# A change to a kernel

A Trainium2 kernel in Tile. Each change is traced through the code before it is run; then its result is given, and at the end why.

## The inputs

From the reference program:

~~~python
D_MODEL = 1024
BATCH = 1
SEQ = 512
DEPTH = 2
HEAD_DIM = 64
ATTN_GROUPS = ((128, 1), (512, 4), (2048, 16))
N_GROUPS = len(ATTN_GROUPS)
HEADS_PER_GROUP = 6
N_ATTN_HEADS = N_GROUPS * HEADS_PER_GROUP
ATTN_WIDTH = N_ATTN_HEADS * HEAD_DIM
ATTN_OUT_WIDTH = HEADS_PER_GROUP * HEAD_DIM
NUM_BUCKETS = 32
MAX_DISTANCE = 2048
RET_HEADS = 4
RET_QK_DIM = 256
RET_V_DIM = 2 * RET_QK_DIM
RET_QK_WIDTH = RET_HEADS * RET_QK_DIM
RET_V_WIDTH = RET_HEADS * RET_V_DIM
RET_CHUNK = 128
ROPE_BASE = 10000.0
D_FF = -(-8 * D_MODEL // (3 * 256)) * 256
ALPHA = (2 * DEPTH) ** 0.25
BETA = (8 * DEPTH) ** -0.25
LN_EPS = 1e-5
GN_EPS = 1e-5
SPLIT_SIZES = (ATTN_WIDTH, ATTN_WIDTH, ATTN_WIDTH,
               RET_QK_WIDTH, RET_QK_WIDTH, RET_V_WIDTH, RET_V_WIDTH,
               D_MODEL, D_MODEL)
IN_COLS = sum(SPLIT_SIZES)
SPLIT_POINTS = tuple(int(v) for v in np.cumsum(SPLIT_SIZES)[:-1])
kernel_name = "hybrid_dilated_attn_retention_deepnorm"
def setup_inputs(seed: int = 0) -> dict:
    key = jax.random.key(seed)
    ks = jax.random.split(key, 14)
    f32 = jnp.float32
    def nrm(k, shape, scale):
        return jax.random.normal(k, shape, f32) * scale
    return {
        "x": nrm(ks[0], (BATCH, SEQ, D_MODEL), 1.0),
        "rel_bias": nrm(ks[1], (NUM_BUCKETS, N_ATTN_HEADS), 0.2),
        "w_in": nrm(ks[2], (DEPTH, D_MODEL, IN_COLS), D_MODEL ** -0.5),
        "b_in": nrm(ks[3], (DEPTH, IN_COLS), 0.02),
        "w_attn_proj": nrm(ks[4], (DEPTH, ATTN_OUT_WIDTH, D_MODEL), BETA * ATTN_OUT_WIDTH ** -0.5),
        "w_ret_proj": nrm(ks[5], (DEPTH, RET_V_WIDTH, D_MODEL), BETA * RET_V_WIDTH ** -0.5),
        "w_out": nrm(ks[6], (DEPTH, D_MODEL, D_MODEL), BETA * D_MODEL ** -0.5),
        "ln1_g": 1.0 + nrm(ks[7], (DEPTH, D_MODEL), 0.02),
        "ln1_b": nrm(ks[8], (DEPTH, D_MODEL), 0.02),
        "w_ffn_gate": nrm(ks[9], (DEPTH, D_MODEL, D_FF), D_MODEL ** -0.5),
        "w_ffn_up": nrm(ks[10], (DEPTH, D_MODEL, D_FF), D_MODEL ** -0.5),
        "w_ffn_down": nrm(ks[11], (DEPTH, D_FF, D_MODEL), BETA * D_FF ** -0.5),
        "ln2_g": 1.0 + nrm(ks[12], (DEPTH, D_MODEL), 0.02),
        "ln2_b": nrm(ks[13], (DEPTH, D_MODEL), 0.02),
    }
def setup_inputs(seed=0):
    import zlib
    import numpy as np
    out = dict(_drawn_inputs(seed))
    spreads = {}
    factors = {'rel_bias': 8.0, 'b_in': 8.0}
    for name, (base, spread) in spreads.items():
        noise = np.random.default_rng([zlib.crc32(name.encode()), seed]).standard_normal(out[name].shape)
        drawn = base * np.exp(spread * noise) if base else spread * noise
        out[name] = __import__('jax').numpy.asarray(drawn.astype(out[name].dtype))
    for name, factor in factors.items():
        out[name] = (out[name] * factor).astype(out[name].dtype)
    return out
~~~

## The kernel

This version passes the check below. Parts that the changes do not touch are left out, as marked.

~~~python
import math
from collections import deque
from contextlib import ExitStack
import numpy as np
import concourse.bass as bass
import concourse.tile as tile
from concourse import mybir
from concourse._compat import with_exitstack
F32 = mybir.dt.float32
F32R = mybir.dt.float32r
I32 = mybir.dt.int32
AF = mybir.ActivationFunctionType
ALU = mybir.AluOpType
PSUM = bass.MemoryType.PSUM
DRAM = bass.MemoryType.DRAM
P = 128
S = 512
D = 1024
KD = D // P
NI = S // P
DEPTH = 2
HD = 64
HPG = 6
NG = 3
GW = HPG * HD
AW = NG * GW
NB = 32
MAXD = 2048
RH = 4
RQ = 256
RV = 512
FF = 2816
COLS = 11648
C_QA, C_KA, C_VA = 0, AW, 2 * AW
C_QR = 3 * AW
C_KR = C_QR + RH * RQ
C_VR = C_KR + RH * RQ
C_GR = C_VR + RH * RV
C_GA = C_GR + RH * RV
C_GB = C_GA + D
# ... lines 41 to 45 left out
BK = 32
FPARTS = ((0, 8), (8, 16), (16, 22))
HB = {"A11": 0, "A12": 1, "A22": 2, "S2": 3, "S3": 4, "S4": 5, "S1": 6}
@with_exitstack
def hybrid_kernel(ctx, tc, x, rel_bias, w_in, b_in, w_attn_proj, w_ret_proj, w_out,
                  ln1_g, ln1_b, w_ffn_gate, w_ffn_up, w_ffn_down, ln2_g, ln2_b,
                  c_cos, c_sin, c_dec, c_hot, c_id, out):
    nc = tc.nc
    pe, act, dve, pool = nc.tensor, nc.scalar, nc.vector, nc.gpsimd
    keep = ctx.enter_context(tc.tile_pool(name="keep", bufs=1))
    wp = ctx.enter_context(tc.tile_pool(name="wp", bufs=4))
    wk = ctx.enter_context(tc.tile_pool(name="wk", bufs=6))
    sm = ctx.enter_context(tc.tile_pool(name="sm", bufs=4, side="right"))
    rawp = ctx.enter_context(tc.tile_pool(name="rawp", bufs=8, side="right"))
    drp = ctx.enter_context(tc.tile_pool(name="drp", bufs=1, space=DRAM))
# ... lines 61 to 67 stand in the diff
    xl = keep.tile([P, KD, S], F32R, name="xl")
    xs = keep.tile([P, 4, 2, 4, 256], F32R, name="xs")
    dve.memset(mhalf, -0.5)
    def stage(name, bufs=1, side="left"):
        return tc.tile_pool(name=name, bufs=bufs, side=side, reuse_waits="tile")
    def mm(ps, a, b, start, stop):
        pe.matmul(ps, lhsT=a, rhs=b, start=start, stop=stop, skip_group_check=True)
    def mm3(ps, ah, al, bh, bl, start, stop):
        mm(ps, ah, bh, start, False)
        mm(ps, ah, bl, False, False)
        mm(ps, al, bh, False, stop)
    def psum(name="px"):
        return psm.tile([P, S], F32, tag="mm", name=name)
    def hilo(src, hi, lo):
        act.copy(out=hi, in_=src)
        dve.tensor_tensor(out=lo, in0=src, in1=hi.bitcast(F32), op=ALU.subtract)
    def raw(name="raw"):
        return rawp.tile([P, 1024], F32, tag="raw", name=name)
    def work(name):
        return wk.tile([P, S], F32, tag="w2", name=name)
    def rows(w):
        return w.rearrange("(k p) c -> p k c", p=P)
    def view(t, a, b):
        return t[:, :a * b].rearrange("p (a b) -> p a b", a=a)
    def load(src, a, b):
        v = view(raw(), a, b)
        for v_, s_ in pieces(v, src):
            nc.sync.dma_start(v_, s_)
        return v
# ... lines 97 to 101 left out
    def unit(v):
        a, b = v.shape[1], v.shape[2]
        h = view(wp.tile([P, 1024], F32R, tag="whi", name="whi"), a, b)
        l = view(wp.tile([P, 1024], F32R, tag="wlo", name="wlo"), a, b)
        hilo(v, h, l)
        return h, l
# ... lines 108 to 122 left out
        for _ in range(3):
# ... lines 124 to 127 left out
    side, rate, credit, awaited = deque(), [1.0], [0.0], [0] * NI
    def tick(us):
        if side:
            credit[0] += rate[0] * us
            while side and credit[0] >= 1.0:
                credit[0] -= 1.0
                side.popleft()()
    def pace(us):
        rate[0], credit[0] = len(side) / us, 0.0
    def drain():
        while side:
            side.popleft()()
    def nothing():
        pass
    def need(*tiles):
        while any(awaited[i] for i in tiles):
            side.popleft()()
    STEP = 0.68
    def to_xT(src, i, cp, late=None):
# ... lines 147 to 165 left out
        (a11, a12), (a21, a22) = cp
# ... lines 167 to 176 left out
        for hf in range(2):
# ... lines 178 to 187 left out
        out_ = [tuple(view(wp.tile([P, 1024], F32R, tag=t, name=t), 4, 256) for t in ("whi", "wlo")) for _ in vs]
        parts = [(hf, slice(q * P, (q + 1) * P), cc) for q, cc in enumerate((c, c2)) for hf in range(2)]
        for hf, cs, cc in parts:
# ... lines 191 to 197 left out
        cs = slice(q * P, (q + 1) * P)
# ... lines 199 to 201 left out
        ps = psum("ps")
# ... lines 203 to 208 left out
        pss = [psum("ps") for _ in tiles]
# ... lines 210 to 218 left out
    def xstat(units, n, st, evict, token_outer=False, toks=range(NI)):
        ks = [(u, kk) for u in units for kk in range(u[0].shape[1])]
# ... lines 221 to 234 left out
    def tail_units(raws):
        out_ = []
        for j, r in enumerate(raws):
            v = xs[:, j].rearrange("p h k t -> p h (k t)").rearrange("p h (a b) -> p h a b", a=2)
            hilo(r, v[:, 0], v[:, 1])
            out_.append((v[:, 0], v[:, 1]))
        return out_
    ORDER = ((1, "A11", "B11"), (2, "A12", "B21"), (5, "S1", "P1"), (3, "S4", "B22"),
             (6, "S2", "P2"), (7, "S3", "P3"), (4, "A22", "P4"))
    CHAIN = {1: "A", 6: "A", 7: "A", 4: "A", 2: "X", 5: "C", 3: "C"}
    FIRST = (1, 2, 5)
    WIDE = tuple(ORDER[i] for i in (0, 2, 4, 1, 5, 3, 6))
    WIDE1 = tuple(ORDER[i] for i in (0, 1, 2, 4, 3, 5, 6))
    class Right:
        def __init__(self, src, shapes, order=ORDER, loads=("B11", "B21", "P1", "P3", "B22"), adds=True):
            self.src, self.shapes, self.order, self.loads, self.adds, self.t = src, shapes, order, loads, adds, {}
        def load(self, *names):
            for n in names:
                if (n, 0) in self.t:
                    continue
                for u, (a, b) in enumerate(self.shapes):
                    r = self.t[n, u] = load(self.src({"P1": "B11", "P3": "B12"}.get(n, n), u), a, b)
                    if n in ("P1", "P3"):
                        pool.dma_start(r, self.src({"P1": "B12", "P3": "B22"}[n], u), accum_op=ALU.add)
# ... lines 259 to 262 left out
                h = view(wp.tile([P, 1024], F32R, tag="whi", name="whi"), a, b)
# ... lines 264 to 282 left out
                    dve.tensor_tensor(out=r, in0=r, in1=self.t["B22" if n == "P2" else "B21", u], op=ALU.add)
# ... lines 284 to 291 left out
    def pair_right(w1, w2, c, order=WIDE):
        def src(b, u):
            k = 4 if b[1] == "2" else 0
            return (w2 if b[2] == "2" else w1)[:, k:k + 4, c:c + 256]
        return Right(src, [(4, 256)], order, ("B11", "P1", "B22", "P3", "B21"))
    def x_left(an, j, ts_):
# ... lines 298 to 304 left out
    def tall(right, n, left, ev, bias_=None):
        ps = {}
        for (i, an, bn), units in zip(ORDER, right.operands()):
            ks = [(u, k) for u in units for k in range(u[0].shape[1])]
            c = CHAIN[i]
            for a in range(2):
# ... lines 311 to 317 left out
                ts_ = slice(a * P, (a + 1) * P)
                for j, ((h, l), k) in enumerate(ks):
                    p_ = ps[c, a]
                    ah, al = left(an, j, ts_)
# ... lines 322 to 330 left out
    def wide(right, left, ev):
        ps = {}
        for (i, an, bn), ((h, l),) in zip(right.order, right.operands()):
            c = CHAIN[i]
            if i in FIRST:
                ps[c] = psum("ps")
            for q in range(2):
                cs = slice(q * P, (q + 1) * P)
                for k in range(4):
                    ah, al = left(an, k, slice(0, 256))
                    mm3(ps[c][:, q * 256:(q + 1) * 256], h[:, k, cs], l[:, k, cs], ah, al,
                        i in FIRST and q == 0 and k == 0, k == 3)
                    tick(STEP / 2)
            ev(i, ps[c])
    def run(g):
        for _ in g:
            pass
    def halves(w, k0, nk, c1, c2, n):
        def src(b, u):
            k = k0 + (sum(nk) if b[1] == "2" else 0) + sum(nk[:u])
            c = c1 if b[2] == "1" else c2
            return w[:, k:k + nk[u], c:c + n]
# ... lines 353 to 370 stand in the diff
            e = slice(BK, 2 * BK)
            dve.tensor_tensor(out=bh[e], in0=r[e], in1=bh[e].bitcast(F32), op=ALU.subtract)
        return make
    def biased(right, n, row, left, right_done):
        sn = {}
        def ev(i, a, ps):
            if i in (1, 5, 6):
                sn[i, a] = work("sn")[:, :n]
                act.copy(out=sn[i, a], in_=ps)
            elif i == 2:
                left(a, ps, sn[1, a])
            elif i == 3:
                dve.tensor_tensor(out=sn[6, a], in0=ps, in1=sn[6, a], op=ALU.subtract)
                right_done(a, sn[6, a])
            elif i == 7:
                dve.tensor_tensor(out=sn[5, a], in0=sn[5, a], in1=ps, op=ALU.subtract)
                right_done(2 + a, sn[5, a])
            elif i == 4:
                left(2 + a, ps, None)
        return tall(right, n, x_left, ev, row)
    bias_d = drp.tile([HPG, L0 + 2 * L1], F32, name="bias_d")
# ... lines 392 to 398 stand in the diff
        dve.memset(tab[NB:NB + 1], NEG)
        pool.dma_start(tab[:NB], rel_bias)
        parts = ((0, 0, L0), (1, L0, L1), (2, L0 + L1, L1))
        for g, o, n in parts:
            pool.dma_start(hots[g][:NB + 1, :n], c_hot[:, o:o + n])
        def one(g, o, n):
            hot = hots[g]
            px = psum()
            mm(px[:HPG, :n], tab[:, g * HPG:(g + 1) * HPG], hot[:NB + 1, :n], True, True)
            bv = work("bv")
            dve.tensor_copy(bv[:HPG, :n], px[:HPG, :n])
            pool.dma_start(bias_d[:, o:o + n], bv[:HPG, :n])
        ops = [lambda a=a: one(*a) for a in parts]
# ... lines 412 to 417 left out
    def attention_pair(hp, qk, v, yp, bias, yaT):
# ... lines 419 to 443 left out
        def turn(i):
            pxs, ss, j0 = wrk[i]
            for od in range(2):
                j1 = j0 if od == 0 else 0
                px = pxs[od].rearrange("p (h c) -> p h c", h=2)
                for hh in range(2):
                    for j in range(j1, 2):
                        pe.transpose(px[:, hh, j * P:(j + 1) * P], ss[od][:, hh, j * P:(j + 1) * P], ident)
                act.copy(out=ss[od][:, :, j1 * P:], in_=px[:, :, j1 * P:])
            latest["sT"] = ss[1]
        def values(i):
            pxs, sTs, j0 = wrk.pop(i)
            px = pxs[0]
            for od in range(2):
                j1 = j0 if od == 0 else 0
                vs = (v[i - 1][:, 0] if i else None, v[i][:, 0]) if od == 0 else (v[i][:, 1], v[i][:, 2])
                for j in range(j1, 2):
                    for hh in range(2):
                        cs = slice(hh * HD, (hh + 1) * HD)
# ... lines 463 to 500 left out
        def turn_weights(od):
            px = weights[od] = psum()
            for i in range(NI):
                pe.transpose(px[:, i * P:(i + 1) * P], wide_[od][:, i * P:(i + 1) * P], ident)
        def combine(od):
# ... lines 506 to 508 left out
            else:
                dve.tensor_tensor(out=yo, in0=yo, in1=weights[od], op=ALU.mult)
                yr = yaT[:, hp].rearrange("p (l r) -> p r l", r=4)
# ... lines 512 to 521 left out
    VB = 288
    NQ = AW // P
    bTs, bQs = [], []
    for ly in range(DEPTH):
        bQs.append(sm.tile([P, NQ], F32, tag="bQ", name="bQ", bufs=2))
        bTs.append(sm.tile([P, COLS // P], F32, tag="bT", name="bT", bufs=2))
    def bias_cols(ly, braw):
        n = COLS // P
        px = psum()
        pe.transpose(px[:, :n], braw, ident[:n, :n])
        dve.tensor_copy(bTs[ly], px[:, :n])
        act.mul(out=bQs[ly], in_=px[:, C_QA // P:C_QA // P + NQ], mul=HD ** -0.5)
    def layer(ly, cp):
        w_l = rows(w_in[ly])
        b_l = b_in[ly]
        bT = bTs[ly]
        def bcol(c):
# ... lines 539 to 545 stand in the diff
        cos = csp.tile([P, S], F32, name="cos")
        sin = csp.tile([P, S], F32, name="sin")
        def slot(name="op", dt=F32R):
            return opp.tile([P, 2, S], dt, tag="op", name=name)
        def turned(t, ts_, hi, lo):
            n = t.shape[2]
            s = view(work("rs"), 2, n)
            cs, sn_ = (a[:, ts_].unsqueeze(1).to_broadcast([P, 2, n]) for a in (cos, sin))
            dve.tensor_tensor(out=s, in0=t, in1=sn_, op=ALU.mult)
            dve.tensor_tensor(out=t, in0=t, in1=cs, op=ALU.mult)
            dve.tensor_tensor(out=t[:, 0], in0=t[:, 0], in1=s[:, 1], op=ALU.subtract)
            dve.tensor_tensor(out=t[:, 1], in0=t[:, 1], in1=s[:, 0], op=ALU.add)
            hilo(t, hi[:, :, ts_], lo[:, :, ts_])
        def rotary(h):
            cq, ck = C_QR + h * RQ, C_KR + h * RQ
            for n_ in "qk":
# ... lines 562 to 568 left out
            def ev(i, ps):
                p2 = ps.rearrange("p (q t) -> p q t", q=2)
# ... lines 571 to 586 left out
        def ret_values_gates(h):
# ... lines 588 to 591 left out
            def left(i, ps, s):
                if s is not None:
                    dve.tensor_tensor(out=s, in0=ps, in1=s, op=ALU.add)
                vr[i] = slot("vr")
                hilo(ps if s is None else s, vr[i][:, 0], vr[i][:, 1])
# ... lines 597 to 599 left out
        with stage("attn") as ap_, stage("attw", 4) as aw:
# ... lines 601 to 622 left out
                def put(v, j, half):
                    for e, (hp, g) in enumerate(pairs):
                        bs = (bQs[ly], bT)[j]
                        c = (0, C_KA // P)[j] + (g * GW + hp * P) // P
                        o_, i_ = qk[hp, g][:, j], v[:, e]
                        if g:
                            o_ = o_.rearrange("p (r l) -> p r l", r=4)[:, :, half * 64:half * 64 + 64]
                            i_ = i_.rearrange("p (l r) -> p r l", r=4)
                        else:
                            o_ = o_[:, half * 256:half * 256 + 256]
                        act.activation(out=o_, in_=i_, func=AF.Identity, bias=bs[:, c:c + 1], scale=(HD ** -0.5, 1.0)[j])
# ... lines 634 to 650 left out
            if ly == 0:
# ... lines 652 to 661 left out
                parts = [[tuple(view(wp.tile([P, 1024], F32R, tag=t, name=t), 4, 256) for t in ("whi", "wlo"))
                          for hf in range(2)] for g in range(2)]
# ... lines 664 to 678 left out
                vecs = bias_vectors([aw.tile([P, S], F32, tag="bias", name="hot") for _ in range(NG)])
# ... lines 680 to 683 left out
                pss = [psum("ps") for _ in tiles]
# ... lines 685 to 692 left out
                def copies():
                    for f in late:
                        f()
                    late.clear()
# ... lines 697 to 714 left out
                drain()
# ... lines 716 to 722 left out
            if ly:
                pss = wstat_halves([(us, j) for us in us0 for j in range(2)])
                drain()
# ... lines 726 to 731 left out
            for t in range(2):
                c1, c2 = C_VA + t * VB, C_VA + (2 + t) * VB
                def put(i, s, c):
                    nc.sync.dma_start(v_d[i * P:(i + 1) * P, c - C_VA:c - C_VA + VB], s)
                def left(i, ps, s, c1=c1):
                    if s is None:
                        s = work("sn")[:, :VB]
                        act.copy(out=s, in_=ps)
                    else:
                        dve.tensor_tensor(out=s, in0=ps, in1=s, op=ALU.add)
                    put(i, s, c1)
                run(biased(halves(w_l, 0, (2, 2), c1, c2, VB), VB, va_row(ly, t),
                           left, lambda i, s, c2=c2: put(i, s, c2)))
            drain()
# ... lines 746 to 748 left out
                    b = aw.tile([P, 2, 2 * P], F32, tag="bias", name="bias")
# ... lines 750 to 766 left out
            bias, tail = {}, []
            load_bias(0)
            for hp in range(HPG // 2):
# ... lines 770 to 776 left out
                if hp == 1:
                    us = qk_units(2, 2)
                    qk_slot(2, 2)
                    qk_put(2, 2, 0, wstat(us, 0))
                drain()
                ops, t_ = attention_pair(hp, [qk[hp, g] for g in range(NG)], load_v(hp), outputs_last if hp == HPG // 2 - 1 else outputs_, bias, yaT)
# ... lines 783 to 787 left out
                for at, f in zip((31, 30, 28, 22, 20, 18, 13, 12, 3), reversed(tail)):
                    ops.insert(at, f)
                side.extend([nothing] * (3, 3, 8)[hp] + ops)
                tail = t_
                pace(25 if hp < 2 else 32)
            n = [nothing]
            side.extend(n * 3 + tail[:1] + n * 8 + tail[1:3] + n * 2 + tail[3:4] + n * 2 + tail[4:5] + n + tail[5:6])
            pace(42)
            rotary(0)
            vg = ret_values_gates(0)
# ... lines 798 to 804 stand in the diff
                heads[h]["p"] = [rp.tile([P, 2, S - j * P], F32R, tag=f"p{j}", name="pj") for j in range(NI)]
                def one(j):
                    n = S - j * P
                    ps = psum()[:, :n]
                    for d in range(2):
                        (kh, kl), (qh, ql) = ([t_[:, d] for t_ in heads[h][n_]] for n_ in "kq")
                        ks = slice(j * P, (j + 1) * P)
                        mm3(ps, kh[:, ks], kl[:, ks], qh[:, j * P:], ql[:, j * P:], d == 0, d == 1)
                    t = work("pt")
                    dve.tensor_tensor(out=t[:, :n], in0=ps, in1=dec[:, :n], op=ALU.mult)
                    sl = heads[h]["p"][j]
                    hilo(t[:, :n], sl[:, 0], sl[:, 1])
                return [lambda j=j: one(j) for j in range(NI)]
            def ret_outputs(h):
                ys = {}
                mv = sm.tile([P, NI, 2], F32, tag="mv4", name="mv", bufs=2)
                def one(i):
# ... lines 822 to 829 left out
                    y = ys[i] = rp.tile([P, RV], F32, tag="yb", name="yb", bufs=4)
# ... lines 831 to 835 left out
                def turn(i):
                    px = psum()
                    for t in range(NI):
                        pe.transpose(px[:, t * P:(t + 1) * P], ys[i][:, t * P:(t + 1) * P], ident)
                    o_ = work("yt")
                    act.copy(out=o_, in_=px)
                    act.dma_start(y_d[h * RV:(h + 1) * RV, i * P:(i + 1) * P].rearrange("(t p) s -> p t s", p=P),
                                  o_.rearrange("p (t s) -> p t s", t=NI))
# ... lines 844 to 848 left out
            for h in range(RH):
                if h:
                    side.extend(ops)
                    pace(18)
                    rotary(h)
                    drain()
                    vg = ret_values_gates(h)
                    side.extend(turns)
                ops = ret_scores(h)
                if h:
                    side.extend([nothing] + ops)
                else:
                    side.extend([nothing] + ops + tail[6:7] + [nothing] * 2 + tail[7:8] + [nothing] + tail[8:] + [nothing])
                pace(15 if h == 0 else 32)
                run(vg)
                drain()
                ops, turns = ret_outputs(h)
# ... lines 866 to 939 stand in the diff
            lnp[:] = [t[:, n * D:(n + 1) * D] for n in range(2)]
# ... lines 941 to 947 stand in the diff
            rs = rstd_of(mv[:, 1:2])
            dve.scalar_tensor_tensor(out=xi, in0=xi, scalar=mv[:, 0:1], in1=g_, op0=ALU.subtract, op1=ALU.mult)
            n = D if dst is None else D // 2
            for c in range(0, D, n):
                o_ = xi[:, c:c + n]
                dve.scalar_tensor_tensor(out=o_, in0=o_, scalar=rs, in1=b_[:, c:c + n], op0=ALU.mult, op1=ALU.add)
# ... lines 954 to 1010 stand in the diff
        cp = []
        def h_put(o_, v, c, step):
            e = c + step * (v.shape[1] - 1) + 1
            hilo(v, o_[:, c:e:step, 0], o_[:, c:e:step, 1])
        def h_sums(o_, a11, a12, a21, a22):
            h_put(o_, a22.unsqueeze(1), HB["A22"], 1)
            dve.tensor_tensor(out=a22, in0=a21, in1=a22, op=ALU.subtract)
            dve.tensor_tensor(out=a21, in0=a11, in1=a21, op=ALU.subtract)
            dve.tensor_tensor(out=a11, in0=a22, in1=a11, op=ALU.subtract)
            dve.tensor_tensor(out=a12, in0=a11, in1=a12, op=ALU.add)
        def ffn_plain(f, o_):
            ug, uu = pair_units(wg_l, f * P), pair_units(wu_l, f * P)
            pgs = wstat_halves([(u, e) for u in (ug, uu) for e in range(2)])
            drain()
            side.extend(x_sums(xc))
            pace(8)
            ts = []
# ... lines 1028 to 1037 left out
        def ffn_pair(f, o_, sums):
            sn = {}
            def ev(i, ps):
                p2 = ps.rearrange("p (q t) -> p q t", q=2)
# ... lines 1042 to 1055 left out
                elif i == 4:
                    v, v0 = sn[5], sn[6]
                    dve.tensor_tensor(out=v, in0=v, in1=p2, op=ALU.mult)
                    if sums:
                        h_sums(o_, v0[:, 0], v0[:, 1], v[:, 0], v[:, 1])
                        h_put(o_, v, HB["S3"], 2)
                        h_put(o_, v0, HB["S2"], 2)
                    else:
                        h_put(o_, v, 2, 1)
            wide(pair_right(wu_l, wg_l, f * P, WIDE1 if f == 2 else WIDE), x_left, ev)
        def down_blocks(f0, f1, ht, first):
            nk = (2,) * ((f1 - f0) // 4)
            def src(b, u):
                k = f0 + (b[1] == "2") + 4 * u
                c = (b[2] == "2") * 512
                return wd_l[:, k:k + 3:2, c:c + 512]
            def left(an, j, ts_):
# ... lines 1073 to 1079 stand in the diff
                    dve.tensor_tensor(out=o_, in0=o_, in1=v, op=op)
            def ev(i, a, ps):
                v = ps
                if i in (5, 6, 7):
                    v = work("sn")
                    act.copy(out=v, in_=ps)
                if i in (1, 2):
                    add(a, 0, v, i == 1)
                elif i == 4:
                    add(2 + a, 0, v, True)
                elif i == 5:
                    add(2 + a, 1, v, True)
                elif i == 7:
                    add(2 + a, 1, v, False, ALU.subtract)
                elif i == 6:
# ... lines 1095 to 1098 left out
        for part, (f0, f1) in enumerate(FPARTS):
            last = part == len(FPARTS) - 1
            ht = []
            for f in range(f0, f1, 2):
                ht.append(fo.tile([P, 7, 2, 256], F32R, tag="op", name="ht"))
# ... lines 1104 to 1107 left out
                if f == 2:
                    drain()
            rate[0], credit[0] = 0.5 / STEP, 0.0
            if not last:
                down_blocks(f0, f1, ht, part == 0)
                continue
            lt = fo.tile([P, 2 * D], F32, tag="op", name="lnp")
            ln_par(lt, ln2_g[ly], ln2_b[ly])
            def h_tok(k, i):
                t, q = ht[k // 2], 2 * (i // 2) + k % 2
                cs = slice(i % 2 * P, (i % 2 + 1) * P)
                return t[:, q, 0, cs], t[:, q, 1, cs]
            def evd(hf, i, ps):
                residual(i, hf, ps, False, True)
# ... lines 1122 to 1129 stand in the diff
                cp.extend(x_copies())
            ends = ((0, (2, 3)), (1, (2,)), (1, (3,))) if not final else ((0, (2,)), (1, (2,)), (0, (3,)), (1, (3,)))
            for hf, toks in ((0, (0, 1)), (1, (0,)), (1, (1,))) + ends:
                xstat(units[hf], 512, h_tok, lambda i, ps, hf=hf: evd(hf, i, ps), toks=toks)
        fin.close()
        return cp
    xcopy = None
    for ly in range(DEPTH):
        xcopy = layer(ly, xcopy)
def _bucket(dist):
# ... lines 1140 to 1142 left out
def _constants():
# ... lines 1144 to 1160 left out
    b2 = np.where((rel1 >= 0) & (rel1 % 4 == 0), bk, NB)
# ... lines 1162 to 1168 left out
def kernel(**inputs):
# ... lines 1170 to 1180 left out
    for name, a in arrays.items():
        args.append(nc.dram_tensor(name, a.shape, mybir.dt.from_np(a.dtype), kind="ExternalInput").ap())
    args.append(nc.dram_tensor("out", (S, D), F32, kind="ExternalOutput").ap())
# ... lines 1184 to 1187 left out
~~~

## The check

Each version is built for the chip and then run in the instruction-level simulator with its race detector on. The run must end, and the outputs must be finite and agree with the reference within bounds. A version can fail by a data race, a semaphore race, a deadlock, NaN or inf, wrong values, a read of memory that it has not written, or a refusal by the build. The simulator fills memory that was never written with NaN and refuses most reads of bytes that still belong to an earlier tile. Tile gives a tile its slot at its first write; tiles of one tag take their slots in the order in which the code first writes them, while other ready work may be reordered; a deadlock over slots is found when the kernel is built. The race detector takes semaphore waits and drains, with what follows from them, as order. Queue order serves between TensorE's matmuls and transposes, except in the row-tile case below; on another engine it does not order a compute instruction's write after an earlier compute instruction's read, whatever the distance. It also counts as data races, when nothing orders them, two engines on one PSUM bank and 32-partition quadrant, reads included; two matmuls from different row tiles of one tiling mode into one bank and quadrant; and two Pool instructions in which different Q7 cores both read or both write the same 16 partitions, the cores being counted from each operand's start partition. A wait on an engine's compute instruction covers its earlier compute instructions. Most reads of SBUF or PSUM bytes last written under another tensor's name are refused, padding included.

## Change 1, to the kernel above

~~~diff
--- before.py
+++ after.py
@@ -61,7 +61,7 @@
     psm = ctx.enter_context(tc.tile_pool(name="psm", bufs=8, space=PSUM))
     ident = keep.tile([P, P], F32, name="ident")
     mhalf = keep.tile([P, 1], F32, name="mhalf")
-    NR = DEPTH * (RH + 2)
+    NR = DEPTH * (RH + 4)
     pick = keep.tile([P, NR], F32R, name="pick")
     bh = keep.tile([P, 1024], F32R, name="bh")
     xh = keep.tile([P, KD, S], F32R, name="xh")
@@ -353,18 +353,23 @@
         return Right(src, [(k, n) for k in nk])
     def va_row(ly, t):
         return DEPTH * RH + 2 * ly + t
+    def gate_row(ly, t):
+        return DEPTH * (RH + 2) + 2 * ly + t
     def bias_rows():
         r = raw("rb")
         pool.memset(r, 0.0)
-        for q in (0, BK):
-            for ly in range(DEPTH):
-                for b2 in range(2):
-                    o, e = b2 * RV, (C_VR, C_GR)[b2]
-                    pool.dma_start(r[q + ly * RH:q + (ly + 1) * RH, o:o + RV],
-                                   b_in[ly, e:e + RH * RV].rearrange("(h n) -> h n", h=RH))
-                    e = C_VA + 2 * b2 * VB
-                    pool.dma_start(r[q + va_row(ly, 0):q + va_row(ly, 2), o:o + VB],
-                                   b_in[ly, e:e + 2 * VB].rearrange("(h n) -> h n", h=2))
+        for ly in range(DEPTH):
+            for b2 in range(2):
+                o, e = b2 * RV, (C_VR, C_GR)[b2]
+                pool.dma_start(r[ly * RH:(ly + 1) * RH, o:o + RV],
+                               b_in[ly, e:e + RH * RV].rearrange("(h n) -> h n", h=RH))
+                e = C_VA + 2 * b2 * VB
+                pool.dma_start(r[va_row(ly, 0):va_row(ly, 2), o:o + VB],
+                               b_in[ly, e:e + 2 * VB].rearrange("(h n) -> h n", h=2))
+                e = (C_GA, C_GB)[b2]
+                pool.dma_start(r[gate_row(ly, 0):gate_row(ly, 2), o:o + S],
+                               b_in[ly, e:e + D].rearrange("(h n) -> h n", h=2))
+        pool.dma_start(r[BK:BK + NR], r[:NR])
         def make():
             dve.tensor_tensor(out=r[:, RV:], in0=r[:, RV:], in1=r[:, :RV], op=ALU.add)
             act.copy(out=bh, in_=r)
@@ -392,7 +397,7 @@
     bias_r = drp.tile([P, HPG * (L0 + 2 * L1)], F32, name="bias_r")
     v_d = drp.tile([S, AW], F32, name="v_d")
     y_d = drp.tile([RH * NI * P, S], F32, name="y_d")
-    g_d = drp.tile([2, KD * P, S], F32, name="g_d")
+    g_d = drp.tile([S, D], F32, name="g_d")
     spill = drp.tile([S, D], F32, name="spill")
     def bias_vectors(hots):
         tab = sm.tile([NB + 1, NG * HPG], F32, tag="tab", name="tab", bufs=1)
@@ -539,7 +544,8 @@
             return bT[:, c // P:c // P + 1]
         heads = [{} for _ in range(RH)]
         lay = ExitStack()
-        yap = lay.enter_context(stage("yap", side="right"))
+        yas, ret = ExitStack(), ExitStack()
+        yap = yas.enter_context(stage("yap", side="right"))
         yaT = yap.tile([P, NG, S], F32, name="yaT")
         opp = lay.enter_context(stage("opp", 9))
         csp = yap
@@ -798,7 +804,8 @@
             for _ in range(4):
                 next(vg)
             drain()
-        with stage("ret") as rp:
+        with ret:
+            rp = ret.enter_context(stage("ret"))
             def ret_scores(h):
                 dec = rp.tile([P, S], F32, tag="dec", name="dec")
                 pool.dma_start(dec, c_dec[h])
@@ -866,74 +873,227 @@
             side.extend(ops + turns)
             wa_l, wr_l = rows(w_attn_proj[ly]), rows(w_ret_proj[ly])
             y_v = rows(y_d)
-            ylow = xs.rearrange("p s h k t -> p (s h k t)").rearrange("p (h k t) -> p h k t", h=2, k=KD)
-            yraw = {}
-            def y_load(q):
-                yraw[q] = load(y_v[:, 2 * q:2 * q + 2], 2, S)
-            def y_parts(k):
-                return (ylow[:, 0, k], ylow[:, 1, k]) if k < KD else (xh[:, k - KD], xl[:, k - KD])
-            def y_put(q):
-                if q < 4:
-                    hilo(yraw[q], ylow[:, 0, 2 * q:2 * q + 2], ylow[:, 1, 2 * q:2 * q + 2])
-                else:
-                    ks = slice(2 * q - KD, 2 * q - KD + 2)
-                    hilo(yraw[q], xh[:, ks], xl[:, ks])
-            def gates(dp, sa, sb):
-                sn = {}
-                def put(o_, v, c, ts_):
-                    for q in range(2):
-                        act.activation(out=o_[:, q, ts_], in_=v[:, q], func=AF.Sigmoid, bias=bcol(c + (2 * dp + q) * P))
-                def ev(i, ps):
-                    p2 = ps.rearrange("p (q t) -> p q t", q=2)
-                    if i in (1, 5, 6):
-                        sn[i] = work("sn").rearrange("p (q t) -> p q t", q=2)
-                        act.copy(out=sn[i], in_=p2)
-                    elif i == 2:
-                        dve.tensor_tensor(out=sn[1], in0=p2, in1=sn[1], op=ALU.add)
-                        put(sa, sn[1], C_GA, slice(0, 256))
-                    elif i == 3:
-                        dve.tensor_tensor(out=sn[6], in0=p2, in1=sn[6], op=ALU.subtract)
-                        put(sb, sn[6], C_GB, slice(0, 256))
-                    elif i == 7:
-                        dve.tensor_tensor(out=sn[5], in0=sn[5], in1=p2, op=ALU.subtract)
-                        put(sb, sn[5], C_GB, slice(256, 512))
-                    elif i == 4:
-                        put(sa, p2, C_GA, slice(256, 512))
-                wide(pair_right(w_l[:, :, C_GA:], w_l[:, :, C_GB:], dp * 256), x_left, ev)
-                act.dma_start(g_d[1, dp * 256:(dp + 1) * 256].rearrange("(e p) s -> p e s", p=P), sb)
-            pace(40)
-            sgs, ya = [], []
+            sga, ya, yb = [None] * NI, [], [[None, None], [None, None]]
+            sbp, sbs, yrs = [rp], [], ExitStack()
             def ya_put(t):
                 ya.append(slot("ya"))
                 hilo(yaT[:, t], ya[t][:, 0], ya[t][:, 1])
-            for dp in range(KD // 2):
-                if dp == KD // 2 - 1:
+            def y_part(a, b, u):
+                k = 8 * b + 4 * u
+                return y_v[:, k:k + 4, a * 256:a * 256 + 256]
+            def y_blocks():
+                yas.close()
+                ret.close()
+                sbp[0] = lay.enter_context(stage("sbp"))
+                yr = yrs.enter_context(stage("yr", side="right"))
+                for a, b in ((0, 0), (1, 0), (1, 1), (0, 1)):
+                    yb[a][b] = [yr.tile([P, 4, 256], F32, tag=f"yr{a}{b}{u}", name="yr") for u in range(2)]
+                    for u in range(2):
+                        nc.sync.dma_start(yb[a][b][u], y_part(a, b, u))
+            def y_put(o, u, r):
+                ks, ts_ = slice(4 * u, 4 * u + 4), slice(o, o + 256)
+                hilo(r, xh[:, ks, ts_], xl[:, ks, ts_])
+            def gates(c):
+                cs = slice(c * S, (c + 1) * S)
+                def left(i, ps, s):
+                    if s is not None:
+                        dve.tensor_tensor(out=s, in0=ps, in1=s, op=ALU.add)
+                    if sga[i] is None:
+                        sga[i] = slot("sg", F32)
+                    act.activation(out=sga[i][:, c], in_=ps if s is None else s, func=AF.Sigmoid)
+                def right(i, t):
+                    sb = sbp[0].tile([P, S], F32, tag="sb", name="sb", bufs=2)
+                    sbs.append(sb)
+                    act.activation(out=sb, in_=t, func=AF.Sigmoid)
+                    act.dma_start(g_d[i * P:(i + 1) * P, cs], sb)
+                return biased(halves(w_l, 0, (2, 2), C_GA + c * S, C_GB + c * S, S), S, gate_row(ly, c), left, right)
+            pace(40)
+            run(gates(0))
+            for n_, _ in enumerate(gates(1)):
+                if n_ == 2:
                     drain()
-                    side.extend([nothing] * 4 + [lambda t=t: ya_put(t) for t in range(NG)] + [lambda q=q: y_load(q) for q in range(2)])
-                    pace(18)
-                sgs.append(slot("sg", F32))
-                gates(dp, sgs[dp], rp.tile([P, 2, S], F32, tag="sb", name="sb"))
+                    side.extend([nothing] + [lambda t=t: ya_put(t) for t in range(NG)] + [y_blocks])
+                    pace(9)
             drain()
-            was = [unit(load(wa_l[:, :, :256], NG, 256))]
-            for dp in range(KD // 2):
-                h, l = was[dp]
-                y_put(dp)
-                if dp < 2:
-                    y_load(dp + 2)
-                if dp + 1 < KD // 2:
-                    was.append(unit(load(wa_l[:, :, (dp + 1) * 256:(dp + 2) * 256], NG, 256)))
-                for e in range(2):
-                    cs = slice(e * P, (e + 1) * P)
+            late = sbs[-3]
+            act.copy(out=xh[:, 0:8:4, 0:1], in_=late[:, 0:2].unsqueeze(2))
+            act.copy(out=xh[:, 0, 256:257], in_=late[:, 0:1])
+            one = sm.tile([P, 1], F32, tag="one", name="one", bufs=1)
+            dve.tensor_scalar(one, late[:, 0:1], 0.0, 1.0, op0=ALU.mult, op1=ALU.add)
+            def block_w(b, u):
+                k = 8 * (b[1] == "2") + 2 * u
+                c = (b[2] == "2") * S
+                return wr_l[:, k:k + 2, c:c + S]
+            was = [[unit(load(wa_l[:, o:o + n, hf * S:(hf + 1) * S], n, S)) for o, n in ((0, 2), (2, 1))] for hf in range(2)]
+            pch = [load(block_w("B11", u), 2, S) for u in range(4)]
+            b21 = [load(block_w("B21", u), 2, S) for u in range(4)]
+            (a11, a12), (a21, a22) = yb
+            s2 = []
+            def add(r, b, u):
+                pool.dma_start(r, block_w(b, u), accum_op=ALU.add)
+            def s1(u):
+                dve.scalar_tensor_tensor(out=a22[u], in0=a21[u], scalar=one, in1=a22[u], op0=ALU.mult, op1=ALU.subtract)
+                hilo(a22[u], xs[:, u, 0], xs[:, u, 1])
+            def s3_raw(u):
+                dve.tensor_tensor(out=a21[u], in0=a11[u], in1=a21[u], op=ALU.subtract)
+            def s2_raw(u):
+                dve.tensor_tensor(out=a22[u], in0=a22[u], in1=a11[u], op=ALU.subtract)
+            def s2_put(u):
+                for q in range(2):
+                    t = slot("s2")
+                    s2.append(t)
+                    h, l = (t[:, e].rearrange("p (k t) -> p k t", k=2) for e in range(2))
+                    hilo(a22[u][:, 2 * q:2 * q + 2], h, l)
+                pool.dma_start(a22[u], y_part(0, 1, u), accum_op=ALU.add)
+            def s3_put(u):
+                y_put(0, u, a21[u])
+                nc.sync.dma_start(a21[u], y_part(1, 1, u))
+            def s4_put(u):
+                hilo(a22[u], xs[:, 2 + u, 0], xs[:, 2 + u, 1])
+            def y_left(an, j, ts_):
+                if an in ("S1", "S4"):
+                    t = xs[:, 2 * (an == "S4") + j // 4]
+                    return t[:, 0, j % 4, ts_], t[:, 1, j % 4, ts_]
+                if an == "S2":
+                    o = j % 2 * 256 + ts_.start
+                    return s2[j // 2][:, 0, o:o + P], s2[j // 2][:, 1, o:o + P]
+                o = 256 * (an[1] == "2" or an == "A12") + ts_.start
+                return xh[:, j, o:o + P], xl[:, j, o:o + P]
+            for u in range(2):
+                y_put(0, u, a11[u])
+            for u in range(2):
+                y_put(256, u, a12[u])
+            more = [lambda f=f, u=u: f(u) for f in (s1, s3_raw, s2_raw, s2_put) for u in range(2)]
+            more += [nothing] * 2 + [lambda f=f, u=u: f(u) for f in (s3_put, s4_put) for u in range(2)]
+            more += [lambda u=u: y_put(256, u, a21[u]) for u in range(2)]
+            wo_l = rows(w_out[ly])
+            b22, wo, stream = [], [], []
+            def emit(n):
+                g, u = divmod(n, 4)
+                if g in (0, 2, 4, 6):
+                    stream.append(unit(pch[u]))
+                    if g < 6:
+                        add(pch[u], ("B12", "B22", "B21")[g // 2], u)
+                elif g == 1:
+                    stream.append(unit(b21[u]))
+                    b22.append(load(block_w("B22", u), 2, S))
+                elif g in (3, 5):
+                    stream.append(unit(b22[u]))
+                    if g == 3:
+                        add(b22[u], "B12", u)
+                else:
+                    stream.append(unit(wo[u]))
+                if g in (5, 6):
+                    wo.append(load(wo_l[:, 2 * u:2 * u + 2, (g - 5) * S:(g - 4) * S], 2, S))
+            for hf in range(2):
+                for i in range(NI):
                     ps = psum("ps")
-                    for t in range(NG):
-                        mm3(ps, h[:, t, cs], l[:, t, cs], ya[t][:, 0], ya[t][:, 1], t == 0, t == NG - 1)
-                    v = sgs[dp][:, e]
+                    ks = [(u, k) for u in was[hf] for k in range(u[0].shape[1])]
+                    for t, ((h, l), k) in enumerate(ks):
+                        yh, yl = (ya[t][:, e, i * P:(i + 1) * P] for e in range(2))
+                        mm(ps, yh, h[:, k], t == 0, False)
+                        mm(ps, yh, l[:, k], False, False)
+                        mm(ps, yl, h[:, k], False, t == NG - 1)
+                    v = sga[i][:, hf]
                     dve.tensor_tensor(out=v, in0=v, in1=ps, op=ALU.mult)
-                pool.dma_start(g_d[0, dp * 256:(dp + 1) * 256].rearrange("(e p) s -> p e s", p=P), sgs[dp])
+                    if hf * NI + i >= 2:
+                        more.pop(0)()
+                    if hf * NI + i in (5, 7):
+                        emit(len(stream))
+            m, mps = [], ExitStack()
+            turns = [0] * NI
+            rate[0], credit[0] = 0.5 / STEP, 0.0
+            gv = {}
+            def g_load(hf, pair, ts):
+                for i, t in zip(pair, ts):
+                    gv[i, hf] = t
+                    nc.sync.dma_start(t, g_d[i * P:(i + 1) * P, hf * S:(hf + 1) * S])
+            def g_slot():
+                t = slot("gb", F32)
+                return [t[:, q] for q in range(2)]
+            def g_small():
+                return [sbp[0].tile([P, S], F32, tag="sb", name="gb", bufs=2) for _ in range(2)]
+            def gated(i, hf, v, o_=None):
+                g, ga = gv[i, hf], sga[i][:, hf]
+                if o_ is None:
+                    o_ = ga
+                dve.tensor_tensor(out=g, in0=g, in1=v, op=ALU.mult)
+                dve.tensor_tensor(out=o_, in0=ga, in1=g, op=ALU.add)
+                turns[i] += 1
+                def turn():
+                    turns[i] -= 1
+                    px = psum()
+                    for d in range(4):
+                        pe.transpose(px[:, d * P:(d + 1) * P], o_[:, d * P:(d + 1) * P], ident)
+                    ts_ = slice(i * P, (i + 1) * P)
+                    hilo(px.rearrange("p (d t) -> p d t", d=4), m[hf][:, 0, :, ts_], m[hf][:, 1, :, ts_])
+                side.extend([nothing] * (1 if i % 2 else 4) + [turn])
+            def copies(pss):
+                ts = [work("sn") for _ in pss]
+                for t, ps in zip(ts, pss):
+                    act.copy(out=t, in_=ps)
+                return ts
+            pss, sn = {}, {}
+            for n in range(28):
+                g, u = divmod(n, 4)
+                i, an, _ = ORDER[g]
+                c = CHAIN[i]
+                emit(n + 2)
+                if more:
+                    more.pop(0)()
+                if n == 10:
+                    assert not more
+                    yrs.close()
+                    mp = mps.enter_context(stage("mp", side="right"))
+                    m.extend(mp.tile([P, 2, 4, S], F32R, name=f"m{hf}") for hf in range(2))
+                if n == 4:
+                    g_load(0, (0, 1), g_slot())
+                elif n == 6:
+                    g_load(1, (0, 1), g_small())
+                elif n == 16:
+                    g_load(1, (2, 3), g_slot())
+                elif n == 21:
+                    g_load(0, (2, 3), g_small())
+                if u == 0 and i in FIRST:
+                    pss[c] = [psum("ps") for _ in range(2)]
+                h, l = stream[n]
+                for k in range(2):
+                    for a in range(2):
+                        ah, al = y_left(an, 2 * u + k, slice(a * P, (a + 1) * P))
+                        p_ = pss[c][a]
+                        mm(p_, ah, h[:, k], i in FIRST and u == 0 and k == 0, False)
+                        mm(p_, ah, l[:, k], False, False)
+                        mm(p_, al, h[:, k], False, u == 3 and k == 1)
+                        tick(STEP)
+                if u < 3:
+                    continue
+                if i in (1, 5, 6):
+                    sn[i] = copies(pss[c])
+                for a in range(2):
+                    if i == 2:
+                        dve.tensor_tensor(out=sn[1][a], in0=pss[c][a], in1=sn[1][a], op=ALU.add)
+                        gated(a, 0, sn[1][a])
+                    elif i == 6:
+                        dve.tensor_tensor(out=sn[6][a], in0=pss["C"][a], in1=sn[6][a], op=ALU.subtract)
+                        gated(a, 1, sn[6][a])
+                    elif i == 7:
+                        dve.tensor_tensor(out=sn[5][a], in0=sn[5][a], in1=pss[c][a], op=ALU.subtract)
+                        gated(2 + a, 1, sn[5][a])
+                    elif i == 4:
+                        if a == 0:
+                            drain()
+                        gated(2 + a, 0, pss[c][a], work("sn"))
+            emit(30)
+            emit(31)
         lay.close()
         fin = ExitStack()
-        fp = fin.enter_context(stage("fin", side="right"))
-        xt = fp.tile([P, NI, D], F32, name="xtok")
+        fp = fin.enter_context(stage("fin"))
+        xt = [fp.tile([P, 2, D], F32, tag=f"xtok{n}", name="xtok") for n in range(2)]
+        res = (x if ly == 0 else spill).rearrange("(h i p) d -> h p i d", p=P, h=2)
+        for t, src in zip(xt, res):
+            pool.dma_start(t, src)
+        def xtok(i):
+            return xt[i // 2][:, i % 2]
         lnp = []
         stats = [sm.tile([P, 2, 6], F32, tag=f"stats{i}", name="stats", bufs=1) for i in range(NI)]
         def ln_par(t, gsrc, bsrc):
@@ -941,7 +1101,7 @@
             for o_, src in zip(lnp, (gsrc, bsrc)):
                 pool.dma_start(o_, src.partition_broadcast(P))
         def norm(i, dst=None):
-            xi = xt[:, i]
+            xi = xtok(i)
             g_, b_ = lnp
             mv = sm.tile([P, 2], F32, tag="mv", name="mv")
             dve.bn_aggr(out=mv, in_=stats[i])
@@ -954,57 +1114,29 @@
                 if dst is not None:
                     nc.sync.dma_start(dst[:, c:c + n], o_)
         def residual(i, hf, ps, first, last):
-            o_ = xt[:, i, hf * 512:(hf + 1) * 512]
+            o_ = xtok(i)[:, hf * 512:(hf + 1) * 512]
             if first:
                 dve.scalar_tensor_tensor(out=o_, in0=o_, scalar=ALPHA, in1=ps, op0=ALU.mult, op1=ALU.add)
             else:
                 dve.tensor_tensor(out=o_, in0=o_, in1=ps, op=ALU.add)
             if last:
                 dve.bn_stats(out=stats[i][:, hf], in_=o_)
-        with stage("mp") as mp:
-            m = mp.tile([P, 2, KD, S], F32R, name="m")
-            xc = [[mp.tile([P, 4, 256], F32, name=f"xc{a}{b}") for b in range(2)] for a in range(2)]
-            res = x if ly == 0 else spill
-            pool.dma_start(xt, res.rearrange("(i p) d -> p i d", p=P))
-            ln_par(mp.tile([P, 2 * D], F32, name="lnp"), ln1_g[ly], ln1_b[ly])
-            def wr_unit(dp, h):
-                return unit(load(wr_l[:, 4 * h:4 * h + 4, dp * 256:(dp + 1) * 256], 4, 256))
-            for dp in range(KD // 2):
-                us = [wr_unit(dp, h) for h in range(2)]
-                if dp == 0:
-                    for q in range(4, 8):
-                        y_load(q)
-                    for q in range(4, 8):
-                        y_put(q)
-                us += [wr_unit(dp, h) for h in range(2, RH)]
-                va, vb = (load(rows(g_d[b, dp * 256:(dp + 1) * 256]), 2, S) for b in range(2))
-                pss = [psum("ps") for _ in range(2)]
-                for hh, (h, l) in enumerate(us):
-                    for e in range(2):
-                        cs = slice(e * P, (e + 1) * P)
-                        for t in range(4):
-                            k = 4 * hh + t
-                            yh, yl = y_parts(k)
-                            mm3(pss[e], h[:, t, cs], l[:, t, cs], yh, yl, k == 0, k == 4 * RH - 1)
-                            tick(STEP)
-                for e in range(2):
-                    d = 2 * dp + e
-                    sa, sb = va[:, e], vb[:, e]
-                    dve.tensor_tensor(out=sb, in0=sb, in1=pss[e], op=ALU.mult)
-                    dve.tensor_tensor(out=sa, in0=sa, in1=sb, op=ALU.add)
-                    hilo(sa, m[:, 0, d], m[:, 1, d])
-            wo_l = rows(w_out[ly])
+        with stage("lp") as lp:
+            xc = [[lp.tile([P, 4, 256], F32, name=f"xc{a}{b}") for b in range(2)] for a in range(2)]
+            ln_par(lp.tile([P, 2 * D], F32, name="lnp"), ln1_g[ly], ln1_b[ly])
             def m_tok(k, i):
-                return m[:, 0, k, i * P:(i + 1) * P], m[:, 1, k, i * P:(i + 1) * P]
-            rate[0], credit[0] = 0.5 / STEP, 0.0
-            for hf in range(2):
-                def evo(i, ps, hf=hf):
-                    residual(i, hf, ps, True, True)
-                    if hf == 1:
-                        norm(i)
-                        side.extend([nothing] * (6, 2, 4, 5)[i] + to_xT(xt[:, i], i, xc))
-                raws = [load(wo_l[:, k:k + 2, hf * 512:(hf + 1) * 512], 2, 512) for k in range(0, KD, 2)]
-                xstat([unit(r) for r in raws] if hf == 0 else tail_units(raws), 512, m_tok, evo, token_outer=(hf == 1))
+                return (m[k // 4][:, e, k % 4, i * P:(i + 1) * P] for e in range(2))
+            def evo(hf, i, ps):
+                residual(i, hf, ps, True, True)
+                if hf == 1:
+                    norm(i)
+                    side.extend([nothing] * (6, 2, 5, 4)[i] + to_xT(xtok(i), i, xc))
+            units = [stream[28:], tail_units(wo[4:])]
+            for hf, toks in ((0, (0, 1)), (1, (0,)), (1, (1,)), (0, (2, 3)), (1, (2,)), (1, (3,))):
+                while any(turns[i] for i in toks):
+                    side.popleft()()
+                xstat(units[hf], S, m_tok, lambda i, ps, hf=hf: evo(hf, i, ps), toks=toks)
+        mps.close()
         fo = fin.enter_context(stage("fo", 4))
         wg_l, wu_l, wd_l = rows(w_ffn_gate[ly]), rows(w_ffn_up[ly]), rows(w_ffn_down[ly])
         final = ly == DEPTH - 1
@@ -1073,7 +1205,7 @@
                 t = ht[j][:, HB[an], :, ts_]
                 return t[:, 0], t[:, 1]
             def add(i, hf, v, fresh, op=ALU.add):
-                o_ = xt[:, i, hf * 512:(hf + 1) * 512]
+                o_ = xtok(i)[:, hf * 512:(hf + 1) * 512]
                 if first and fresh:
                     dve.scalar_tensor_tensor(out=o_, in0=o_, scalar=ALPHA, in1=v, op0=ALU.mult, op1=op)
                 else:
@@ -1122,8 +1254,8 @@
                 if hf == 1:
                     norm(i, out[i * P:(i + 1) * P] if final else None)
                     if not final:
-                        pool.dma_start(spill[i * P:(i + 1) * P], xt[:, i])
-                        side.extend([nothing] * (6, 2, 6, 3)[i] + to_xT(xt[:, i], i, cp))
+                        pool.dma_start(spill[i * P:(i + 1) * P], xtok(i))
+                        side.extend([nothing] * (6, 2, 6, 3)[i] + to_xT(xtok(i), i, cp))
             raws = [[load(wd_l[:, a:a + 2, hf * 512:(hf + 1) * 512], 2, 512) for a in range(f0, f1, 2)] for hf in range(2)]
             units = [[unit(r) for r in raws[0]], tail_units(raws[1])]
             if not final:
~~~

### Trace

1. The hunks in order.
- `NR` grows from 12 to 16; `pick` becomes [128, 16].
- `bias_rows` gains `gate_row`, two gate-bias DMAs per layer, and one SBUF-to-SBUF copy `r[BK:BK + NR] <- r[:NR]`.
- `g_d` becomes [512, 1024], token-major.
- Pool `yap` moves to its own stack `yas`; pool `ret` moves to a stack `ret`.
- The large hunk rewrites gates through `biased`, adds pools `sbp`, `yr`, `mp`, a seven-product `w_ret_proj` on tags `raw` (8), `whi`/`wlo` (4), `op` (9), `mm` (8), `w2` (6), and reuses `xs`, `xh`, `xl`.
- `xt` splits into two tiles in a left-side `fin`; `xtok` replaces `xt[:, i]`.
- Pool `lp` holds `xc` and `lnp`; the `w_out` product uses `stream[28:]` and `tail_units(wo[4:])`.

2. Bias rows. `gate_row` gives 12, 13 and 14, 15, below `NR` = 16. Each DMA writes [2, 512] from 1024 values. `pool.memset(r, 0.0)` covers the padding; the copy reads rows 0..15 into 32..47, ordered by tile dependencies. `make` turns the right half into ba+bb, matching P1 = B11+B12. With c = 1, `halves` reaches column `C_GB + 1024` = 11648 = `COLS`. The bias matmul in `tall` is in lines left out.

3. Pool lifetimes. `y_blocks` runs `yas.close()` after the three `ya_put` in the same deque, and `cos`/`sin` were last used in `rotary(3)`. `ret.close()` follows the `drain()` at `n_ == 2`, which empties `ops + turns`. `y_d` writes therefore precede the `yb` loads. The later exit of `with ret:` finds an empty stack. Left order is `opp`, `ret` (closed), `sbp`; right order is `yap` (closed), `yr` (closed at n = 10), `mp`. `fin` is now left, so `mps.close()` nests properly. Does `right` use `rp` after the close? It reads `sbp[0]` at call time, which `y_blocks` replaces. The yields of `tall` are left out, so the split of `sbs` between the two pools cannot be counted.

4. `late = sbs[-3]`. `sbs` has 8 entries; `gates(1)` appends tokens 0, 1 (product 3) and 2, 3 (product 7), so `late` is `sbs[5]`. With `bufs=2` in one pool, `sbs[7]` needs the slot of `sbs[5]` or of `sbs[6]` if all three are from `sbp`. The release of `sbs[5]` waits for `act.copy(out=xh[:, 0:8:4, 0:1], ...)`. That copy must follow all earlier readers of `xh[:, 0]`, `xh[:, 4]`, column 0 and `xh[:, 0, 256]`. Is there a cycle? Those readers are matmuls at most up to product 4 (A22, read from `xh` or `xs`; `x_left` is left out). Product 4 needs `unit` tiles in `whi`, freed by matmuls, and PSUM chain A, whose `ev` for i = 7 reads `ps` on DVE before the sigmoid. The sigmoid into `sbs[7]` only holds `sn[5, 1]`, one `w2` slot. Product 4 continues chain A after the DVE read, and `left(2 + a, ps, None)` needs no `w2` tile. Tile may reorder ready work on ScalarE, so the blocked sigmoid does not stop `act.copy` of later units. No cycle follows from the printed lines.

5. Are the dummy writes harmful? `xh` columns 0 and 256 are overwritten by `y_put(0, u, a11[u])` and `y_put(256, u, a12[u])`, which cover k 0..7. `one` = late·0 + 1 = 1.0, since a sigmoid is finite. The output dtype F32R on `act.copy` matches `hilo`.

6. The algebra. P1 = B11+B12, P3 = B12+B22 as in `Right.load`. `pch`: g0 B11; add B12 gives g2 P1; add B22 gives g4 B11+B12+B22 = P1+B22 (P2); add B21 gives g6 P2+B21 (P4). `b22`: g3 B22, add B12 gives g5 P3. Left: `s1` a22 = A21−A22 (S1); `s3_raw` a21 = A11−A21 (S3); `s2_raw` a22 = S1−A11 (S2); accumulate A12 gives S4 = S2+A12.
- C11 = M1+M2 = A11B11+A12B21, correct.
- Chain A after 6: M1+S2·P2. Chain C: S1·P1+S4·B22. C12 = C − A = S1P1 + S2B22 + A12B22 − A11B11 − S2P1 − S2B22 = A11P1 − A11B11 + A12B22, correct.
- C22 = sn5 − (M1+M6+M7). A11 terms: −B11+P2−P3 = 0. A21 terms: P1−P2+P3 = B12. A22 terms: −P1+P2 = B22. Correct.
- C21 = M1+M6+M7+A22·P4. A11: B11−P2+P3 = 0. A21: P2−P3 = B11. A22: −P2+P4 = B21. Correct.
The evacuation at `i == 6` reads `pss["C"]`, complete since g3.

7. Left operand timing. `more` has 16 entries; six pop in the `was` loop (indices 2..7), ten at n = 0..9, so the assert at n = 10 holds. n = 0, 1: `s2_put`; 2, 3: nothing; n = 4, 5: `s3_put` overwrites `xh[..., 0:256]` after A11 matmuls at n = 0..3; n = 6, 7: `s4_put`, needed at n = 12; n = 8, 9: A22 reloaded from `y_part(1, 1, u)` into columns 256.., after A12 at n = 4..7. `y_left` offset is 0 for A11 and S3, 256 for A12 and A22. `s2[j // 2]` with `j % 2 * 256` matches k = 4u+2q.

8. Slots. `raw`: four `was` loads, then `pch` and `b21` take all 8 as the `was` raws release. `b22[u]` replaces `b21[u]`; `wo[0..3]` replace `b22` at g5; `wo[4..7]` replace `pch` at g6. Peak 8. `whi`: `was` uses 4; `emit(0)` at index 5 takes a slot of `was[0]`; `stream[28..31]` hold 4, and 30, 31 wait only on matmuls at n = 26, 27. `op`: 4 `sg` + 3 `ya` = 7, `s2` 0, 1 make 9, `s2` 2, 3 follow the `ya` release, giving 8. `g_slot` at n = 4 makes 9 and releases after `gated(a, 0)` at n = 7; n = 16 reuses it. Small tiles of n = 6 release at n = 19, before n = 21. Tag `sb` tiles all have shape [128, 512]. PSUM: chains A, C plus X peak at 6 banks, with turns in the rest. `w2`: sn1 (freed n = 7), sn5, sn6 (freed n = 19), two `work("sn")`; at most 4.

9. `m`. First `turn` is queued at n = 7 behind 4 `nothing`; ticks give 0.5 credit each, 2 pops per n. n = 7's ticks precede the queueing; n = 8, 9 pop the four `nothing`; the turn pops at n = 10 after `m.extend`. `m[hf]` is then valid. All eight (i, hf) turns are written before use, guarded by `turns[i]`. `tail_units` overwrites `xs` after S4's last read at n = 15.

10. Space. Right: `yr` 32 KiB replaces `yap` (10 KiB), then `mp` 32 KiB. Left: `sbp` 4 KiB replaces `ret`. Phase `lp`: keep about 68.6, wp 32, wk 12, rawp 32, `fin` 16, `lp` 24, `mp` 32 would give 216 KiB? Correction: `xh`, `xl` 16 each, `xs` 32, `bh` 4, so keep is 68.6; `xc` 16 + `lnp` 8 = 24; `m` is 2·2·4·512·4 B = 32 KiB. The passing code held the same `m`, `xc`, `lnp`, `xt` together, so this total equals a phase already built. The `yr` phase: 144.6 + `opp` 36 + `sbp` 4 + `yr` 32 = 216.6 plus `sm`, against 216.6 plus `sm` in that built phase: equal size, so it should fit, with little margin.

11. Weighing. No printed line forces a fault. The riskiest accesses are the `late` read, closed by free ScalarE reordering in step 4, and the tight space in step 10, equal to a phase that builds. The forecast is a pass, with deadlock or refusal for space as the residual risks.

Verdict before the run: it passes the check (chance of passing: 66 in 100).

### Result

The version passed the check. It also gave the right result on a Trainium2 chip.

## Why change 1 passed

A near version deadlocked:

~~~text
DeadlockException: Deadlock detected!
Tile xtok_6769 (needed by I-6771, InstDMACopy from kernel.py::1094) is waiting for a slot of tag 'xtok' (without tag= or offset=, a tile's tag is its name) of pool 'fin' (bufs=1); all of that tag's slots are held by xtok_6768.
Tile whi_7395 (needed by I-7397, InstTensorCopy from kernel.py::265) is waiting for a slot of tag 'whi' (without tag= or offset=, a tile's tag is its name) of pool 'wp' (bufs=4); all of that tag's slots are held by whi_7114, whi_7118, whi_7126, whi_7130.
[cut]
~~~

From that version to this one:

~~~diff
--- before.py
+++ after.py
@@ -888,5 +888,5 @@
                 yr = yrs.enter_context(stage("yr", side="right"))
                 for a, b in ((0, 0), (1, 0), (1, 1), (0, 1)):
-                    yb[a][b] = [yr.tile([P, 4, 256], F32, name=f"yr{a}{b}") for _ in range(2)]
+                    yb[a][b] = [yr.tile([P, 4, 256], F32, tag=f"yr{a}{b}{u}", name="yr") for u in range(2)]
                     for u in range(2):
                         nc.sync.dma_start(yb[a][b][u], y_part(a, b, u))
@@ -1089,5 +1089,5 @@
         fin = ExitStack()
         fp = fin.enter_context(stage("fin"))
-        xt = [fp.tile([P, 2, D], F32, name="xtok") for _ in range(2)]
+        xt = [fp.tile([P, 2, D], F32, tag=f"xtok{n}", name="xtok") for n in range(2)]
         res = (x if ly == 0 else spill).rearrange("(h i p) d -> h p i d", p=P, h=2)
         for t, src in zip(xt, res):
~~~

The change could most easily have broken where several tiles that must be live together come from a pool with one slot per tag. `stage` defaults to `bufs=1`, and the message states the rule: without `tag=` or `offset=`, a tile's tag is its name.

In the near version both `xt` tiles were `name="xtok"` in `fin`, so they shared one slot. The message shows this: `xtok_6769`, needed by the DMA I-6771, waits for the slot held by `xtok_6768`. That holder is `xt[0]`, which stays live through `residual`, `norm` and the FFN `add` calls. The `w_out` loop reaches `xtok(2)` before any FFN work, and the FFN `add` calls on `xt[0]` depend on its result, so the slot is never released. The `whi_7395` wait is likely a downstream block of that cycle. The earlier kernel had one `xt` tile of shape `[P, NI, D]`, which needed only one slot.

``tag=f"xtok{n}"`` gives each half its own slot.

The `yr` hunk removes the same pattern: `name=f"yr{a}{b}"` put u = 0 and u = 1 on one slot. In code order `s1(0)` and `s1(1)` both come before `s3_raw(0)`, so the uses of `a21[0]` and `a21[1]` overlap. The printed part of the message does not name `yr`, and no run has that hunk alone, so whether it would have deadlocked by itself is not shown. ``tag=f"yr{a}{b}{u}"`` gives all 8 tiles their own slots.

The trace in hindsight. The forecast was right, but the trace never checked the tags in the `bufs=1` pools `fin` and `yr`, the lines separating pass from deadlock. Steps 6 to 9 closed the algebra, ordering and shared-tag slots.

Two figures recount as written. In step 10, `xh`, `xl`, `xs` and `bh` take 16+16+32+4 = 68 KiB, and `ident`, `pick` and `mhalf` bring keep to about 68.6. In step 8, `w2` peaks at 4, at n = 19, when `sn[5]` and `sn[6]` hold two tiles each.

Steps 2, 3 and 4 rested on left-out lines of `tall` and `x_left`. The pass settles the `late` cycle and the space doubt.

To carry over. When a change splits one tile into several or creates tiles in a loop from a `bufs=1` pool, check that tiles live at the same time have distinct tags or enough `bufs`, since without `tag=` or `offset=` a tile's tag is its name, and with `bufs=1` a shared tag means a shared slot.
